# A change to a kernel

A Trainium2 kernel in raw Bass. Each change is traced through the code before it is run; then its result is given, and at the end why.

## The inputs

From the reference program:

~~~python
D_MODEL = 1024
BATCH = 1
SEQ = 256
DEPTH = 2
EPS = 1e-6
ROPE_THETA = 10000.0
NEG_INF = -1e30
D_FF = 2816
N_BRANCH = 3
MIX_WIDTH = 512
MLA_HEADS = 8
MLA_Q_RANK = 256
MLA_KV_RANK = 128
MLA_NOPE = 64
MLA_ROPE = 32
MLA_V = 64
MLA_QK = MLA_NOPE + MLA_ROPE
ATTN_BLOCK_Q = 128
GDN_HEADS = 4
GDN_DK = 128
GDN_DV = 128
GDN_CONV = 4
GDN_CHUNK = 64
MOBA_HEADS = 8
MOBA_DH = 64
MOBA_BLOCK = 256
MOBA_TOPK = 3
MOBA_QCHUNK = 64
IN_SPLITS = (
    MLA_Q_RANK,
    MLA_KV_RANK,
    MLA_ROPE,
    GDN_HEADS * GDN_DK,
    GDN_HEADS * GDN_DK,
    GDN_HEADS * GDN_DV,
    GDN_HEADS,
    GDN_HEADS,
    GDN_HEADS * GDN_DV,
    3 * MOBA_HEADS * MOBA_DH,
    N_BRANCH * D_MODEL,
)
D_IN = sum(IN_SPLITS)
SC_GROUPS = 8
SC_WIDTH = 512
SC_WIDTH_CONV = 3
CF_GROUPS = 8
CF_WIDTH = 512
CF_WIDTH_CONV = 31
EV_IN = 3 * SC_WIDTH + 2 * CF_WIDTH
EV_OUT_IN = SC_WIDTH + CF_WIDTH
LRU_HEADS = 8
LRU_WIDTH = 512
LRU_BLOCK = LRU_WIDTH // LRU_HEADS
LRU_CONV = 4
LRU_C = 8.0
def setup_inputs(seed=0):
    out = dict(first_inputs(seed))
    for name, value in second_inputs(seed + 1).items():
        if name != "x":
            out[name + "_2"] = value
    return out
def setup_inputs(seed=0):
    import zlib
    import numpy as np
    out = dict(_drawn_inputs(seed))
    spreads = {}
    factors = {'ffa_norm': 2.938,
     'mla_cq_norm': 8.0,
     'mla_ckv_norm': 8.0,
     'mla_q_norm': 8.0,
     'mla_k_norm': 8.0,
     'gdn_out_norm': 4.845,
     'moba_q_norm': 8.0,
     'moba_k_norm': 8.0,
     'ffb_norm': 3.761,
     'ev_cf_conv_b_2': 20.542,
     'ev_cf_ln_g_2': 21.388,
     'ev_cf_ln_b_2': 64.0,
     'od_lru_conv_b_2': 200.0,
     'od_lru_ba_2': 200.0,
     'od_lru_bx_2': 200.0,
     'od_q_norm_g_2': 143.672,
     'od_k_norm_g_2': 154.743,
     'ffn_conv_b_2': 64.0,
     'mix_norm_g_2': 2.86,
     'ffn_norm_g_2': 8.0,
     'od_lru_wa_2': 47.504,
     'od_lru_wx_2': 29.104,
     'od_lru_lam_2': 48.304,
     'od_lru_conv_w_2': 8.0}
    for name, (base, spread) in spreads.items():
        noise = np.random.default_rng([zlib.crc32(name.encode()), seed]).standard_normal(out[name].shape)
        drawn = base * np.exp(spread * noise) if base else spread * noise
        out[name] = jnp.asarray(drawn.astype(out[name].dtype))
    for name, factor in factors.items():
        out[name] = (out[name] * factor).astype(out[name].dtype)
    return out
~~~

## The kernel

This version passes the check below. Parts that the changes do not touch are left out, as marked.

~~~python
from contextlib import ExitStack
import numpy as np
import concourse.bass as bass
from concourse import mybir
F32 = mybir.dt.float32
F32R = mybir.dt.float32r
ACT = mybir.ActivationFunctionType
ALU = mybir.AluOpType
AX = mybir.AxisListType
PART = 128
TOK = 256
TT = TOK // PART
# ... lines 13 to 22 left out
AHEAD = SLOTS - 1
# ... lines 24 to 49 left out
    at, n = {}, 0
    def run(name, count):
        nonlocal n
        at[name] = n
# ... lines 54 to 117 left out
    at, n = {}, 0
    for name, width in items:
        at[name] = (n, n + width)
# ... lines 121 to 177 left out
    def at(self, l, step):
        return self.sem, l * len(self.steps) + self.steps[step] + 1
# ... lines 180 to 195 left out
DVE2_STEPS = ["cen0", "cen1", "lnvar", "lndiag", "ysc_lo0", "ysc_lo1", "yb0", "yb1", "o2_0", "o2_1", "o2_lo0", "o2_lo1", "lamz", "dg", "xc", "sp4", "xin", "gin", "dgcol", "m2", "dvark", "dk", "dvarq", "ylru", "ylru_lo"]
ACT2_STEPS = ["cf0", "cf1", "lnsq0", "lnsq1", "ysc_hi0", "ysc_hi1", "lnth0", "lnth1", "o2_hi0", "o2_hi1", "spe", "lgsq", "rth", "ith", "a", "tq", "gth", "mult", "ksq", "qsq", "kT", "qT", "ylru_hi"]
POOL2_STEPS = ["lnrs", "drsk", "drsq"]
def build(nc, stream, params, consts, late_in, x_in, out):
    with ExitStack() as ctx:
# ... lines 201 to 219 left out
        ps = ctx.enter_context(nc.psum_tensor("ps", [PART, 8, 512], F32))
# ... lines 221 to 225 left out
        hi_ready, split_ready, unit_used = sem("hi_ready"), sem("split_ready"), sem("unit_used")
# ... lines 227 to 248 left out
        PE, DV, AC, PO = pe_ev[0], dve_ev[0], act_ev[0], pool_ev[0]
        PE2, DV2 = Events(sem("pe_step2"), PE2_STEPS), Events(sem("dve_step2"), DVE2_STEPS)
# ... lines 251 to 257 left out
        lru_copy, dil_copy = sem("lru_copy"), sem("dil_copy")
# ... lines 259 to 281 left out
        def bank(b, lo=0, hi=512):
# ... lines 283 to 437 left out
        def _(act):
# ... lines 439 to 443 left out
            def split(u, j=0):
                if u >= UNITS:
                    return
                act.wait_ge(raw_loaded[u % RAW], 16 * (u // RAW + 1 + 2 * j))
                if u >= SLOTS:
                    act.wait_ge(unit_used, u - SLOTS + 1 + 6 * j)
                nc.scalar.activation(w_hi[:, u % SLOTS, :], raw[:, u % RAW, :], ACT.Copy).then_inc(hi_ready, 1)
# ... lines 451 to 773 left out
            def even():
# ... lines 775 to 803 left out
                for p in range(2):
                    act.wait_ge(*DV2.at(0, f"cen{p}"))
# ... lines 806 to 816 left out
                for p in range(2):
                    act.wait_ge(*DV2.at(0, f"yb{p}"))
# ... lines 819 to 821 left out
                for p in range(2):
                    act.wait_ge(*DV2.at(0, f"o2_{p}"))
                    nc.scalar.activation(a_hi[:, 12 + 2 * p:14 + 2 * p, :], o2[:, 4 + 2 * p:6 + 2 * p, :], ACT.Copy
                                         ).then_inc(*AC2.sig(0, f"o2_hi{p}"))
                for k in range(3, 8):
                    split(e0 + k + AHEAD)
            def odd():
                n0 = POS["lru_in"]
                split(n0 - 1 + AHEAD)
                for q in range(4):
                    split(n0 + 2 * q + AHEAD); split(n0 + 2 * q + 1 + AHEAD)
                act.wait_ge(*DV2.at(0, "lamz"))
                link(nc.scalar.activation(sc[:, 288:292], sc[:, 284:288], ACT.Abs))
                nc.scalar.activation(sc[:, 292:296], sc[:, 288:292], ACT.Exp, scale=-1.0).then_inc(*AC2.sig(0, "spe"))
                act.wait_ge(lru_copy, 4)
                nc.scalar.activation(gin, lg, ACT.Square).then_inc(*AC2.sig(0, "lgsq"))
                d0 = POS["dil_in"]
                def dil_split(*units):
                    for i in units:
                        split(d0 + i + AHEAD)
                act.wait_ge(rs_ready, NORMS - 1)
                def dil_evac(i):
                    g, n = DIL_ORDER[i], 4 if i < 4 else 2
                    act.wait_ge(unit_used, d0 + 4 * i + n)
                    b, w = DIL_BANK[i], 128 * n
                    for j in range(TT):
                        e = nc.scalar.activation(qkv[:, j, 512 * g:512 * g + w], bank(b + j, 0, w), ACT.Copy, scale=sc[:, 4 + j:5 + j])
                    e.then_inc(dil_copy, 1)
                def squares(i, copied):
                    act.wait_ge(dil_copy, copied)
                    nc.scalar.activation(dsq[i], dil[i], ACT.Square).then_inc(*AC2.sig(0, i + "sq"))
                for o, b, bias, step in ((thr, 2, "lru_ba", "r"), (thi, 4, "lru_bx", "i")):
                    act.wait_ge(*PE2.at(0, step))
                    for i in range(4):
                        q = nc.scalar.activation(o[:, i, :], bank(b + i // 2, (i % 2) * TOK, (i % 2 + 1) * TOK), ACT.Tanh,
                                                 scale=0.5, bias=half(bias, i))
                    q.then_inc(*AC2.sig(0, step + "th"))
                dil_split(0)
                act.wait_ge(*DV2.at(0, "sp4"))
                act.wait_ge(*AC2.at(0, "rth"))
                for i in range(4):
                    k = sc[:, 296 + i:297 + i]
                    q = nc.scalar.activation(aa[:, i, :], thr[:, i, :], ACT.Exp, scale=k, bias=k)
                q.then_inc(*AC2.sig(0, "a"))
                dil_split(1)
                for i in range(4):
                    k = sc[:, 296 + i:297 + i]
                    q = nc.scalar.activation(tqb[:, i, :], thr[:, i, :], ACT.Tanh, scale=k, bias=k)
                q.then_inc(*AC2.sig(0, "tq"))
                dil_split(2)
                act.wait_ge(*DV2.at(0, "gin"))
                nc.scalar.activation(gin, gin, ACT.Tanh, scale=0.7978845608028654).then_inc(*AC2.sig(0, "gth"))
                dil_split(3)
                dil_evac(0)
                act.wait_ge(*DV2.at(0, "m2"))
                nc.scalar.activation(thr, thr, ACT.Sqrt).then_inc(*AC2.sig(0, "mult"))
                dil_split(4, 5, 6, 7)
                dil_evac(1)
                squares("k", 2)
                dil_split(8, 9, 10, 11)
                dil_evac(2)
                squares("q", 3)
                act.wait_ge(*PE2.at(0, "kT"))
                nc.scalar.activation(flat(kTd), ps[:, 3:6, :], ACT.Copy, scale=dgain).then_inc(*AC2.sig(0, "kT"))
                act.wait_ge(*PE2.at(0, "qT"))
                nc.scalar.activation(flat(qTd), ps[:, 0:3, :], ACT.Copy).then_inc(*AC2.sig(0, "qT"))
                dil_split(12)
                def d_exps(h):
                    p = h % 2
                    act.wait_ge(d_nmax, h + 1)
                    s = sc[:, 304 + 16 * p:320 + 16 * p]
                    for g in range(DG):
                        rs = [drs["q"][:, 12 * j + DH * g + h:12 * j + DH * g + h + 1] for j in range(TT)]
                        nc.scalar.activation(Pd[p][:, g, 0:128], bank(3 * p + g, 0, 128), ACT.Exp, bias=s[:, 0:1],
                                             scale=rs[0], accum_out=s[:, 2 + g:3 + g])
                        q = nc.scalar.activation(Pd[p][:, g, 128:384], bank(3 * p + g, 128, 384), ACT.Exp, bias=s[:, 1:2],
                                                 scale=rs[1], accum_out=s[:, 5 + g:6 + g])
                    q.then_inc(d_exp, 1)
                def od_split(k):
                    split(POS["od_out"] + k + AHEAD)
                dil_split(13)
# ... lines 903 to 924 stand in the diff
                od_split(5)
            def d_turned(h):
                act.wait_ge(d_ptps, h + 1)
                nc.scalar.activation(PTd[h % 2], ps[:, 3 * (h % 2):3 * (h % 2) + 3, 0:384], ACT.Copy).then_inc(d_pt, 1)
            def d_high(pair):
                act.wait_ge(d_o, pair + 1)
                nc.scalar.activation(a_hi[:, 12 + pair, :], bank(6, TOK * pair, TOK * (pair + 1)), ACT.Copy).then_inc(d_hi, 1)
            t, F = 0, 0
            for l in range(DEPTH):
                ffn_norm(t, ("ffa", l)); t += 1
                ffn(POS["ffa", l], F); F += FT
                act.wait_ge(params_loaded, 32)
                mix_norm(l, t); t += 1
                mixer(l)
                ffn_norm(t, ("ffb", l)); t += 1
                if l:
                    lo, hi = HALVED["cfconv"]
                    for j in range(TAP_STEP):
                        act.dma_start(wrep[TAP_ROWS * j:TAP_ROWS * (j + 1), :, :],
                                      params[:, lo:hi].rearrange("(q c) n -> c q n", c=TAP_ROWS)).then_inc(taps_loaded, 16)
                ffn(POS["ffb", l], F); F += FT
            for i, mix in enumerate((even, odd)):
                ffn_norm(t, ("mix2", i)); t += 1
                mix()
                if i == 0:
                    act.dma_start(late, late_in).then_inc(late_loaded, 16)
                ffn_norm(t, ("ffn2", i)); t += 1
                ffn(POS["ffn", i], F, conv=True); F += FT
        @block.gpsimd
        def _(pool):
            chain = [0]
            nc.gpsimd.memset(nhalf[:], -0.5).then_inc(pool_chain, 1)
            pool.wait_ge(pool_chain, 1)
            def rsqrt(o, i):
                n = i.shape[1]
                return nc.gpsimd.tensor_tensor(o, i, nhalf[:, 0:n], ALU.pow)
            def norm(t):
                pool.wait_ge(var_ready, t + 1)
                rsqrt(sc[:, 4:6], sc[:, 2:4]).then_inc(rs_ready, 1)
            def mixer(l):
                pool.wait_ge(*DV.at(l, "cvar"))
                rsqrt(sc[:, 228:232], sc[:, 224:228]).then_inc(*PO.sig(l, "crs"))
                pool.wait_ge(*DV.at(l, "gvar"))
                rsqrt(sc[:, 112:128], sc[:, 128:144]).then_inc(*PO.sig(l, "grs"))
                pool.wait_ge(*AC.at(l, "AT"))
                for m in range(1, LEVELS - 1):
                    if m >= 3:
                        pool.wait_ge(*PE.at(l, ("U", m - 2)))
                    nc.gpsimd.tensor_tensor(ATMh[m % 2], ATh, each(const("mt", (m - 1) * 64, 64), 8), ALU.mult
                                            ).then_inc(*PO.sig(l, ("ATM", m)))
                    if m == 3:
                        pool.wait_ge(*DV.at(l, "mobavar"))
                        rsqrt(sc[:, 192:224], sc[:, 160:192]).then_inc(*PO.sig(l, "mobars"))
                pool.wait_ge(*DV.at(l, "ovar"))
                rsqrt(sc[:, 152:160], sc[:, 144:152]).then_inc(*PO.sig(l, "ors"))
                pool.wait_ge(*DV.at(l, "mlavark"))
                rsqrt(sc[:, 208:224], sc[:, 176:192]).then_inc(*PO.sig(l, "mlarsk"))
                pool.wait_ge(*DV.at(l, "mlavarq"))
                rsqrt(sc[:, 192:208], sc[:, 160:176]).then_inc(*PO.sig(l, "mlarsq"))
            t = 0
            for l in range(DEPTH):
                norm(t); t += 1
                norm(t); t += 1
                mixer(l)
                norm(t); t += 1
            n_taps = 4 * TAP_STEP * TAP_GROUPS
            pool.wait_ge(mix_ready, 4 * DEPTH)
            nc.gpsimd.memset(wcomp, 0.0).then_inc(taps_set, 1)
            pool.wait_ge(taps_loaded, 16 * TAP_STEP)
            pool.wait_ge(taps_set, 1)
            for j in range(TAP_STEP):
                r, m = slice(TAP_ROWS * j, TAP_ROWS * (j + 1)), len(range(j, CFK, TAP_STEP))
                for i in range(4):
                    o = wcomp[r, TAP_STEP * TAP_GROUPS * i:TAP_STEP * TAP_GROUPS * (i + 1)].rearrange("p (q g) -> p q g", g=TAP_GROUPS)
                    nc.gpsimd.tensor_copy(o[:, :, 0:m], wrep[r, :, CFK * i + j:CFK * (i + 1):TAP_STEP]).then_inc(taps_set, 1)
            pool.wait_ge(taps_set, 1 + 4 * TAP_STEP)
            for c in range(4):
                part = slice(n_taps // 4 * c, n_taps // 4 * (c + 1))
                nc.gpsimd.tensor_tensor(wtap[:, part, :], each(const("rows"), n_taps // 4), over(wcomp[:, part], TAP_ROWS), ALU.mult
                                        ).then_inc(taps_set, 1)
            norm(t); t += 1
            pool.wait_ge(*DV2.at(0, "lnvar"))
# ... lines 1007 to 1009 left out
            for i in "kq":
                pool.wait_ge(*DV2.at(0, f"dvar{i}"))
# ... lines 1012 to 1014 left out
        def _(dve):
# ... lines 1016 to 1026 left out
            def split(u, j=0):
                if u >= UNITS:
                    return
                dve.wait_ge(hi_ready, u + 1 + 6 * j)
                V.tensor_tensor(w_lo[:, u % SLOTS, :], raw[:, u % RAW, :], w_hi[:, u % SLOTS, :], ALU.subtract
                                ).then_inc(split_ready, 1)
# ... lines 1033 to 1594 left out
            def even(t):
# ... lines 1596 to 1638 left out
                def short_low(q):
                    dve.wait_ge(*AC2.at(0, f"ysc_hi{q}"))
                    V.tensor_tensor(a_lo[:, 8 + 2 * q:10 + 2 * q, :], o2[:, 2 * q:2 * q + 2, :], a_hi[:, 8 + 2 * q:10 + 2 * q, :],
                                    ALU.subtract).then_inc(*DV2.sig(0, f"ysc_lo{q}"))
# ... lines 1643 to 1652 left out
                for i in range(4):
                    e = V.scalar_tensor_tensor(cf[:, i, :], bank(4, 0, TOK), -1.0 / 512, cf[:, i, :], ALU.mult, ALU.add)
                    if i % 2:
                        e.then_inc(*DV2.sig(0, f"cen{i // 2}"))
# ... lines 1657 to 1663 left out
                V.tensor_scalar(sc[:, 278:280], bank(5, 0, 2), 1.0 / 512, EPS, ALU.mult, ALU.add).then_inc(*DV2.sig(0, "lnvar"))
# ... lines 1665 to 1667 left out
                V.tensor_scalar(diag[:, 128:256], ident, sc[:, 277:278], None, ALU.mult).then_inc(*DV2.sig(0, "lndiag"))
# ... lines 1669 to 1674 left out
                for p in range(2):
                    for i in (2 * p, 2 * p + 1):
                        n[i] = tick(V.scalar_tensor_tensor(cf[:, i, :], cf[:, i, :], half("lng", i), bank(4, 0, TOK), ALU.mult, ALU.mult))
                    for i in (2 * p, 2 * p + 1):
                        need(n[i])
                        e = V.tensor_scalar(cf[:, i, :], cf[:, i, :], half("lnb", i), None, ALU.add)
                        if i % 2:
                            e.then_inc(*DV2.sig(0, f"yb{p}"))
# ... lines 1683 to 1686 left out
                for p in range(2):
                    dve.wait_ge(*AC2.at(0, f"lnth{p}"))
                    V.scalar_tensor_tensor(flat(o2[:, 4 + 2 * p:6 + 2 * p, :]), flat(lnth[:, 2 * p:2 * p + 2, :]), 1.0,
                                           flat(cf[:, 2 * p:2 * p + 2, :]), ALU.add, ALU.mult).then_inc(*DV2.sig(0, f"o2_{p}"))
                for p in range(2):
                    dve.wait_ge(*AC2.at(0, f"o2_hi{p}"))
                    V.tensor_tensor(a_lo[:, 12 + 2 * p:14 + 2 * p, :], o2[:, 4 + 2 * p:6 + 2 * p, :], a_hi[:, 12 + 2 * p:14 + 2 * p, :],
                                    ALU.subtract).then_inc(*DV2.sig(0, f"o2_lo{p}"))
                for k in range(2, 7):
                    split(POS["ev_out"] + k + AHEAD)
            def odd(t):
                n0 = POS["lru_in"]
                link(V.memset(lx[:, :, 0:LK - 1], 0.0))
                V.tensor_scalar(sc[:, 284:288], whole("lam", 0, 4), -1.0, None, ALU.mult).then_inc(*DV2.sig(0, "lamz"))
                token_factors(t, n0, orow, False)
                V.tensor_tensor(diag[:, 0:DD], whole("dilq", 0, DD), whole("dilk", 0, DD), ALU.mult)
                V.tensor_tensor(diag[:, DD:2 * DD], whole("dilq", 0, DD), whole("dilk", 0, DD), ALU.mult).then_inc(*DV2.sig(0, "dg"))
                n = [0] * 4
                for q in range(4):
# ... lines 1706 to 1710 left out
                    if q < 2:
                        dve.wait_ge(lru_copy, q + 1)
                        for k in range(LK):
                            for i in (2 * q, 2 * q + 1):
# ... lines 1715 to 1720 left out
                                if (k, i) == (LK - 1, 3):
                                    e.then_inc(*DV2.sig(0, "xc"))
                                else:
                                    n[i] = tick(e)
                d0 = POS["dil_in"]
                dve.wait_ge(*AC2.at(0, "spe"))
                sp = sc[:, 296:300]
                log1p(sc[:, 292:296], sp, sc[:, 248:252], sc[:, 256:260], sc[:, 264:268])
                link(V.scalar_tensor_tensor(sp, sc[:, 284:288], 0.0, sp, ALU.max, ALU.add))
                V.tensor_scalar(sp, sp, -4.0, None, ALU.mult).then_inc(*DV2.sig(0, "sp4"))
                split(d0 + AHEAD)
                dve.wait_ge(*AC2.at(0, "ith"))
                V.scalar_tensor_tensor(flat(thi), flat(thi), 1.0, flat(xc), ALU.add, ALU.mult).then_inc(*DV2.sig(0, "xin"))
                dve.wait_ge(*AC2.at(0, "lgsq"))
                link(V.tensor_scalar(flat(gin), flat(gin), 0.044715, 1.0, ALU.mult, ALU.add))
                V.tensor_tensor(flat(gin), flat(gin), flat(lg), ALU.mult).then_inc(*DV2.sig(0, "gin"))
                split(d0 + 1 + AHEAD)
                dve.wait_ge(*PE2.at(0, "dgT"))
                V.tensor_copy(dgain, bank(1, 0, 1)).then_inc(*DV2.sig(0, "dgcol"))
                split(d0 + 2 + AHEAD)
                dve.wait_ge(*AC2.at(0, "tq"))
                link(V.tensor_tensor(flat(thr), flat(aa), flat(aa), ALU.mult))
                link(V.scalar_tensor_tensor(flat(tqb), flat(thr), 1.0, flat(tqb), ALU.add, ALU.mult))
                V.tensor_scalar(flat(thr), flat(tqb), -1.0, 2.0 ** -100, ALU.mult, ALU.max).then_inc(*DV2.sig(0, "m2"))
                split(d0 + 3 + AHEAD)
                dve.wait_ge(*AC2.at(0, "gth"))
                tick(V.scalar_tensor_tensor(flat(gin), flat(gin), 1.0, flat(lg), ALU.add, ALU.mult))
                for i in range(4, 8):
                    split(d0 + i + AHEAD)
                def variances(i):
                    dve.wait_ge(*AC2.at(0, i + "sq"))
                    link(V.tensor_reduce(dss[i], flat(dsq[i]).rearrange("p (a b) -> p a b", b=DD), AX.X, ALU.add))
                    V.tensor_scalar(dss[i], dss[i], 1.0 / DD, EPS, ALU.mult, ALU.add).then_inc(*DV2.sig(0, f"dvar{i}"))
                variances("k")
                split(d0 + 8 + AHEAD)
                dve.wait_ge(*AC2.at(0, "mult"))
                link(V.scalar_tensor_tensor(flat(tqb), flat(tqb), -2.0 ** -100, flat(thr), ALU.is_le, ALU.mult))
                dve.wait_ge(*DV2.at(0, "xin"))
                link(V.scalar_tensor_tensor(flat(thi), flat(thi), 0.5, flat(tqb), ALU.mult, ALU.mult))
                for i in range(4):
                    scan = tick(V.tensor_tensor_scan(tqb[:, i, :], aa[:, i, :], thi[:, i, :], 0.0, ALU.mult, ALU.add))
                dve.wait_ge(*PO2.at(0, "drsk"))
                for j in range(TT):
                    r = dil["k"][:, j, :].rearrange("p (a b) -> p a b", b=DD)
                    e = V.tensor_tensor(r, r, over(drs["k"][:, 12 * j:12 * j + 12], DD), ALU.mult)
                e.then_inc(*DV2.sig(0, "dk"))
                split(d0 + 9 + AHEAD)
                variances("q")
                for i in range(10, 13):
                    split(d0 + i + AHEAD)
                rq = drs["q"]
                def dmax(h):
                    p = h % 2
                    dve.wait_ge(d_scores, h + 1)
                    s, mx = sc[:, 304 + 16 * p:320 + 16 * p], sc[:, 336 + 8 * p:344 + 8 * p]
                    v = ps[:, 3 * p:3 * p + 3, 0:384]
                    link(V.tensor_tensor(v, v, dneg, ALU.add))
                    V.tensor_reduce(mx[:, 0:3], v[:, :, 0:128], AX.X, ALU.max)
                    link(V.tensor_reduce(mx[:, 3:6], v[:, :, 128:384], AX.X, ALU.max))
                    if h == 0:
                        dve.wait_ge(*PO2.at(0, "drsq"))
                        link(V.tensor_scalar(rq, rq, DD ** -0.5, None, ALU.mult))
                    m = mx[:, 0:6].rearrange("p (t g) -> p t g", t=TT)
                    link(V.tensor_tensor(m, m, rq.rearrange("p (t g h) -> p t g h", t=TT, h=DH)[:, :, :, h], ALU.mult))
                    link(V.tensor_reduce(mx[:, 6:8], m, AX.X, ALU.max))
                    V.tensor_scalar(s[:, 0:2], mx[:, 6:8], -1.0, None, ALU.mult).then_inc(d_nmax, 1)
                def dnorm(h):
                    p = h % 2
                    dve.wait_ge(d_exp, h + 1)
                    s, rec = sc[:, 304 + 16 * p:320 + 16 * p], sc[:, 312 + 16 * p:316 + 16 * p]
                    link(V.tensor_reduce(rec[:, 0:2], s[:, 2:8].rearrange("p (a b) -> p a b", b=3), AX.X, ALU.add))
                    link(V.reciprocal(rec[:, 2:4], rec[:, 0:2]))
                    tick(V.tensor_scalar(Pd[p][:, :, 0:128], Pd[p][:, :, 0:128], rec[:, 2:3], None, ALU.mult))
                    V.tensor_scalar(Pd[p][:, :, 128:384], Pd[p][:, :, 128:384], rec[:, 3:4], None, ALU.mult).then_inc(d_p, 1)
                def part(j):
                    dve.wait_ge(unit_used, POS["od_out"] + j + 1)
                    for q in range(TT):
                        v = x[:, q, TOK * j:TOK * (j + 1)]
                        e = V.tensor_tensor(v, bank(7, q * TOK, (q + 1) * TOK), v, ALU.add)
                        if q:
                            e.then_inc(part_read, 1)
                        else:
                            tick(e)
                def od_split(k):
# ... lines 1805 to 1836 stand in the diff
                dve.wait_ge(d_hi, pair + 1)
                V.tensor_tensor(a_lo[:, 12 + pair, :], bank(6, TOK * pair, TOK * (pair + 1)), a_hi[:, 12 + pair, :], ALU.subtract).then_inc(d_lo, 1)
            split(0)
            for c in range(KC):
                gained_low(0, c, ("ffa", 0))
            split(1)
            split(2)
            square_sums()
            for u in range(3, AHEAD):
                split(u)
            dve.wait_ge(consts_loaded, 16)
            t, F = 0, 0
            for l in range(DEPTH):
                t += 1
                ffn(POS["ffa", l], F, t - 1); F += FT
                if l == 0:
                    dve.wait_ge(params_loaded, 32)
                    V.tensor_scalar(par[:, 0:N_HALVED], par[:, 0:N_HALVED], 0.5, None, ALU.mult).then_inc(halved, 1)
                    dve.wait_ge(halved, 1)
                update(t, POS["ffa", l] + 3 * FT, 1.0)
                mix_norm(l, t); t += 1
                mixer(l)
                update(t, POS["out", l] + 8, 0.5, ("ffb", l))
                t += 1
                ffn(POS["ffb", l], F, t - 1); F += FT
                update(t, POS["ffb", l] + 3 * FT, 1.0, ("ffa", l + 1) if l == 0 else ("mix2", 0))
            for i, (mix, end) in enumerate(((even, POS["ev_out"] + 8), (odd, POS["od_out"] + 6))):
                mix(t); t += 1
                update(t, end, 1.0, ("ffn2", i))
                t += 1
                ffn(POS["ffn", i], F, t - 1, conv=True); F += FT
                if i == 0:
                    update(t, POS["ffn", i] + 3 * FT, 1.0, ("mix2", 1))
                else:
                    store(t, POS["ffn", i] + 3 * FT)
        @block.tensor
        def _(pe):
            def mm(o, a, b, start=True, stop=True, **k):
                return nc.tensor.matmul(o, a, b, start=start, stop=stop, **k)
            def first_stat():
                pe.wait_ge(consts_set, 1)
                pe.wait_ge(consts_loaded, 16)
                pe.wait_ge(sq_sum, 1)
                for q in range(2):
                    for j in range(TT):
                        i = mm(bank(5, j, j + 1), ssum[:, q, 128 * j:128 * j + 128], ones[:, 0:1], start=(q == 0 and j == 0),
                               stop=(q == 1), skip_group_check=True)
                i.then_inc(stat_ready, 1)
            def first_turn():
                pe.wait_ge(consts_loaded, 16)
                for i in range(4):
                    n, j = i // TT, i % TT
                    for c in range(4):
                        e = nc.tensor.transpose(bank(i, 128 * c, 128 * c + 128), x_feat[:, 4 * n + c, 128 * j:128 * j + 128], ident)
                    e.then_inc(x_turned, 1)
            def turn_x(t, banks):
                for n in range(2):
                    pe.wait_ge(x_ready, 4 * (t - 1) + 2 * n + 2)
                    for c in range(4 * n, 4 * n + 4):
                        for j in range(TT):
                            o = turned_at(c, banks)[:, 128 * j:128 * j + 128]
                            e = nc.tensor.transpose(o, x[:, j, 128 * c:128 * c + 128], ident)
                        e.then_inc(turned, 1)
            def ffn_spread(t):
                pe.wait_ge(diag_ready, t + 1)
                mm(bank(5, 0, TOK), ones[:], diag[:]).then_inc(bc_ready, 1)
            def mix_spread(l, t):
                pe.wait_ge(xg_copied, 8 * l + 8)
                pe.wait_ge(diag_ready, t + 1)
                mm(bank(7, 0, TOK), ones[:], diag[:]).then_inc(bc_ready, 1)
            def fm(u, o, j=0, t=None, middle=None):
                s = u % SLOTS
                pe.wait_ge(split_ready, u + 1 + 6 * j)
                for k in range(KC):
                    if t is not None:
                        pe.wait_ge(h_ready, 8 * t + k + 1)
                    if middle and k == KC // 2:
                        middle()
                    w = slice(k * 128, (k + 1) * 128)
# ... lines 1916 to 2066 left out
            def attention(l, kind, q, k, v, lead):
# ... lines 2068 to 2077 left out
                def turn(j):
                    g = n0 + j
                    pe.wait_ge(p_ready, g + 1)
                    for e in range(2):
                        for b in range(3):
                            i = nc.tensor.transpose(bank(2 + e, 128 * b, 128 * b + 128), Pb[g % 2][:, e, 128 * b:128 * b + 128], ident)
                    i.then_inc(pt_ps, 1)
# ... lines 2085 to 2100 left out
                for j in range(4):
# ... lines 2102 to 2107 left out
                    turn(j)
# ... lines 2109 to 2308 left out
            def even(t):
# ... lines 2310 to 2355 left out
                pe.wait_ge(*DV2.at(0, "lndiag"))
                mm(bank(4, 0, TOK), ones[:], diag[:]).then_inc(*PE2.sig(0, "lnbc"))
                pe.wait_ge(pair_read, 8)
                pe.wait_ge(*DV2.at(0, "ysc_lo0"))
                km_tokens(POS["ev_out"], 8, True, False)
                km_tokens(POS["ev_out"] + 1, 9, False, False)
                pe.wait_ge(*DV2.at(0, "ysc_lo1"))
                km_tokens(POS["ev_out"] + 2, 10, False, False)
                km_tokens(POS["ev_out"] + 3, 11, False, False)
                for k in range(4, 8):
                    pe.wait_ge(*DV2.at(0, f"o2_lo{(k - 4) // 2}"))
                    km_tokens(POS["ev_out"] + k, 8 + k, False, k == 7)
            def odd(t):
# ... lines 2369 to 2374 left out
                d0 = POS["dil_in"]
                def dil_units(i, first=0, count=4):
                    b = DIL_BANK[i]
                    for n in range(first, first + count):
                        if i < 4:
                            tm(d0 + 4 * i + n, b, 512, 2, 2 * n, n == 0, n == 3)
                        else:
                            tm(d0 + 16 + n, b, 256, 4, 4 * n, n == 0, n == 1)
                pe.wait_ge(*DV2.at(0, "xc"))
                pe.wait_ge(late_loaded, 16)
                for name, b, step in (("wa", 2, "r"), ("wx", 4, "i")):
                    lo = LATE[name][0]
                    for i in range(4):
                        e = mm(bank(b + i // 2, (i % 2) * TOK, (i % 2 + 1) * TOK), late[:, lo + 128 * i:lo + 128 * i + 128], xc[:, i, :])
                    e.then_inc(*PE2.sig(0, step))
                pe.wait_ge(*DV2.at(0, "dg"))
                nc.tensor.transpose(bank(1, 0, 128), diag[:, 0:128], ident).then_inc(*PE2.sig(0, "dgT"))
                pe.wait_ge(lru_copy, 3)
                dil_units(0)
                pe.wait_ge(lru_copy, 4)
                pe.wait_ge(*AC2.at(0, "rth"))
                dil_units(1)
                pe.wait_ge(*DV2.at(0, "dgcol"))
                dil_units(2)
                pe.wait_ge(dil_copy, 1)
                dil_units(3, 0, 1)
                def turned(qk, step):
                    for c in range(6):
                        for tt in range(2):
                            o = (c % 2) * TOK + 128 * tt
                            e = nc.tensor.transpose(bank(3 * qk + c // 2, o, o + 128),
                                                    qkv[:, tt, DW * qk + 128 * c:DW * qk + 128 * c + 128], ident)
                    e.then_inc(*PE2.sig(0, step))
                pe.wait_ge(*DV2.at(0, "dk"))
                pe.wait_ge(*AC2.at(0, "ith"))
                pe.wait_ge(dil_copy, 2)
                turned(1, "kT")
                pe.wait_ge(dil_copy, 3)
                turned(0, "qT")
                dil_units(3, 1, 1)
                pe.wait_ge(*AC2.at(0, "qT"))
                def scores(pair):
                    if pair:
                        pe.wait_ge(d_pt, 2)
                    for g in range(DG):
                        for n, r in enumerate(hrow):
                            mm(bank(3 * n + g, 0, 128), qTd[r, 2 * g + pair, 0:128], kTd[r, 2 * g + pair, 0:128])
                        for n, r in enumerate(hrow):
                            e = mm(bank(3 * n + g, 128, 384), qTd[r, 2 * g + pair, 128:256], kTd[r, 2 * g + pair, :])
                            if g == DG - 1:
                                e.then_inc(d_scores, 1)
                def turn(h):
                    pe.wait_ge(d_p, h + 1)
                    for g in range(DG):
                        for b in range(3):
                            e = nc.tensor.transpose(bank(3 * (h % 2) + g, 128 * b, 128 * b + 128),
                                                    Pd[h % 2][:, g, 128 * b:128 * b + 128], ident)
                    e.then_inc(d_ptps, 1)
                def pv(pair):
                    pe.wait_ge(d_pt, 2 * pair + 2)
                    o = [ps[r, 6, TOK * pair:TOK * (pair + 1)] for r in hrow]
                    def vd(tt, g, n):
                        lo = 2 * DW + 64 * (4 * g + 2 * pair + n)
                        return qkv[:, tt, lo:lo + 64]
                    for g in range(DG):
                        for n in range(2):
                            mm(o[n], vd(0, g, n), PTd[n][:, g, 0:256], start=(g == 0), stop=False, skip_group_check=True)
                        for n in range(2):
                            e = mm(o[n][:, 128:256], vd(1, g, n), PTd[n][:, g, 256:384], start=False, stop=(g == DG - 1),
                                   skip_group_check=True)
                    e.then_inc(d_o, 1)
                def part(j):
                    u = POS["od_out"] + j
                    if j:
                        pe.wait_ge(part_read, j)
                    s = u % SLOTS
                    pe.wait_ge(split_ready, u + 1)
                    for tt in range(TT):
                        o, tk = bank(7, tt * TOK, (tt + 1) * TOK), slice(128 * tt, 128 * tt + 128)
                        for k in range(4):
                            w = slice(k * 256, k * 256 + 256)
                            mm(o, a_hi[:, 8 + k, tk], w_hi[:, s, w], start=(k == 0), stop=False)
                            mm(o, a_hi[:, 8 + k, tk], w_lo[:, s, w], start=False, stop=False)
                            e = mm(o, a_lo[:, 8 + k, tk], w_hi[:, s, w], start=False, stop=(k == 3))
# ... lines 2459 to 2481 stand in the diff
            t, F = 0, 0
            for l in range(DEPTH):
                ffn(POS["ffa", l], F, t); F += FT; t += 1
                mixer(l, t); t += 1
                ffn(POS["ffb", l], F, t); F += FT; t += 1
            for i, mix in enumerate((even, odd)):
                mix(t); t += 1
                ffn(POS["ffn", i], F, t); F += FT; t += 1
def kernel(**inputs):
    import concourse.bacc as bacc
    from concourse.bass_utils import run_bass_kernel_spmd as run
    a = {k: np.asarray(v) for k, v in inputs.items()}
    stream = np.zeros((UNITS, PART, UC), np.float32)
    def fm(u, w):
        n = w.shape[1] // 128
        stream[u:u + n] = w.reshape(8, 128, n, 128).transpose(2, 1, 0, 3).reshape(n, 128, UC)
    def tm(u, w, kts=2):
        n, c = w.shape[0] // (128 * kts), w.shape[1]
        stream[u:u + n].reshape(n, 128, kts, UC // kts)[:, :, :, :c] = w.reshape(n, kts, 128, c).transpose(0, 2, 1, 3)
    def km(u, w):
        stream[u:u + w.shape[0] // 128] = w.reshape(-1, 128, DM)
    def ffn(u, gate, up, down):
        g = np.empty((3 * FT, 128, UC), np.float32)
        gt, ut = (w.reshape(8, 128, FT, 128).transpose(2, 1, 0, 3).reshape(FT, 128, UC) for w in (gate, up))
        dt = down.reshape(FT, 128, DM)
        g[0], g[1] = gt[0], ut[0]
        g[2:3 * FT - 1:3], g[3:3 * FT - 1:3], g[4:3 * FT - 1:3], g[3 * FT - 1] = gt[1:], ut[1:], dt[:-1], dt[-1]
        stream[u:u + 3 * FT] = g
    for l in range(DEPTH):
        for n in ("ffa", "ffb"):
            w = a[n + "_w_in"][l]
            ffn(AT[n, l], w[:, :FF], w[:, FF:], a[n + "_w_out"][l])
        cuts = np.cumsum([QR, KVR, LR, 512, 512, 512, GH, GH, 512, 1536])
        cq, ckv, kr, gq, gk, gv, gb, ga, gz, m, gl = np.split(a["w_in"][l], cuts, axis=1)
        tm(AT["small", l], np.concatenate([cq, ckv, kr, gb, ga], 1))
        fm(AT["gdn", l], np.concatenate([gq, gk, gv], 1))
        fm(AT["z", l], gz)
        for i in range(3):
            tm(AT["moba", l] + 4 * i, m[:, 512 * i:512 * i + 512])
        for i in range(3):
            fm(AT["gates_" + "abc"[i], l], gl[:, 1024 * i:1024 * i + 1024])
        uq, ukv = a["mla_w_uq"][l], a["mla_w_ukv"][l]
        tm(AT["up", l], uq[:, :512])
        tm(AT["up", l] + 1, uq[:, 512:])
        stream[AT["up", l] + 2] = ukv.reshape(128, LH, 2, 64).transpose(0, 2, 1, 3).reshape(128, UC)
        b = a["w_branch"][l].reshape(3, 4, 128, 4, 256).transpose(3, 0, 2, 1, 4).reshape(12, 128, UC)
        stream[AT["branch", l]:AT["branch", l] + 12] = b
        km(AT["out", l], a["w_out"][l])
        ffn(AT["ffn", l], a["ffn_w_gate_2"][l], a["ffn_w_up_2"][l], a["ffn_w_down_2"][l])
    scb, scc, scx, cfa, cfg = (w.reshape(DM, 4, 128) for w in np.split(a["ev_w_in_2"][0], 5, axis=1))
    fm(AT["ev_in"], np.stack([cfa, cfg], 2).reshape(DM, 1024))
    fm(AT["ev_in"] + 8, np.stack([scc, scx], 2).reshape(DM, 1024))
    fm(AT["ev_in"] + 16, scb.reshape(DM, 512))
    km(AT["ev_out"], a["ev_w_out_2"][0])
    od = a["od_w_in_2"][0]
    fm(AT["lru_in"], od[:, :1024])
    for i in range(4):
        tm(AT["dil_in"] + 4 * i, od[:, 1024 + 512 * i:1536 + 512 * i])
    tm(AT["dil_in"] + 16, od[:, 3072:], 4)
    km(AT["od_out"], a["od_w_out_2"][0])
    params = np.zeros((PART, N_HALVED + N_WHOLE), np.float32)
    def put(name, v, where=WHOLE, base=N_HALVED):
        lo, hi = where[name]
        params[:, base + lo:base + hi] = v
    def feat(v):
        return np.moveaxis(v.reshape(*v.shape[:-1], -1, 128), -1, 0)
    halved = lambda name, v: put(name, v, HALVED, 0)
    taps = lambda v: np.swapaxes(feat(v), 1, 2).reshape(128, -1)
    for l in range(DEPTH):
        halved(("gconv", l), taps(a["gdn_conv"][l]))
        halved(("gout", l), a["gdn_out_norm"][l][:, None])
        halved(("fconv", l), taps(np.concatenate([a["ffn_conv_w_2"][l], a["ffn_conv_b_2"][l][None]])))
        for n, k in (("ffa", "ffa_norm"), ("mix", "mix_norm"), ("ffb", "ffb_norm"), ("mix2", "mix_norm_g_2"),
                     ("ffn2", "ffn_norm_g_2")):
            put((n, l), feat(a[k][l]))
        put(("cgain", l), feat(np.concatenate([a["mla_cq_norm"][l], a["mla_ckv_norm"][l]])))
        for n, k in (("mlaq", "mla_q_norm"), ("mlak", "mla_k_norm"), ("mobaq", "moba_q_norm"), ("mobak", "moba_k_norm"),
                     ("alog", "gdn_a_log"), ("dtb", "gdn_dt_bias")):
# ... lines 2560 to 2586 left out
~~~

## The check

Each version is built for the chip and then run in the instruction-level simulator with its race detector on. The run must end, and the outputs must be finite and agree with the reference within bounds. A version can fail by a data race, a semaphore race, a deadlock, NaN or inf, wrong values, a read of memory that it has not written, or a refusal by the build. The simulator fills memory that was never written with NaN and refuses most reads of bytes that still belong to an earlier tile. The race detector takes semaphore waits and drains, with what follows from them, as order. Queue order serves between TensorE's matmuls and transposes, except in the row-tile case below; on another engine it does not order a compute instruction's write after an earlier compute instruction's read, whatever the distance. It also counts as data races, when nothing orders them, two engines on one PSUM bank and 32-partition quadrant, reads included; two matmuls from different row tiles of one tiling mode into one bank and quadrant; and two Pool instructions in which different Q7 cores both read or both write the same 16 partitions, the cores being counted from each operand's start partition. A wait on an engine's compute instruction covers its earlier compute instructions. Most reads of SBUF or PSUM bytes last written under another tensor's name are refused, padding included.

## Change 1, to the kernel above

~~~diff
--- before.py
+++ after.py
@@ -903,22 +903,23 @@
                 d_exps(0)
                 dil_evac(3)
                 d_exps(1)
+                dil_split(14)
                 d_turned(0)
-                dil_split(14, 15)
                 act.wait_ge(*DV2.at(0, "ylru"))
                 nc.scalar.activation(a_hi[:, 8:12, :], thi, ACT.Copy).then_inc(*AC2.sig(0, "ylru_hi"))
+                d_turned(1)
+                dil_split(15)
+                dil_evac(4)
                 dil_split(16)
-                d_turned(1)
-                dil_split(17)
-                dil_evac(4)
-                od_split(0)
                 d_exps(2)
                 d_high(0)
                 d_exps(3)
+                d_turned(2)
+                dil_split(17)
+                od_split(0)
+                d_turned(3)
                 od_split(1)
-                d_turned(2)
                 od_split(2)
-                d_turned(3)
                 od_split(3)
                 d_high(1)
                 od_split(4)
@@ -1805,32 +1806,32 @@
                     split(POS["od_out"] + k + AHEAD)
                 dve.wait_ge(late_loaded, 16)
                 dmax(0)
-                split(d0 + 13 + AHEAD)
                 dmax(1)
                 dnorm(0)
+                split(d0 + 13 + AHEAD)
                 need(scan)
                 V.scalar_tensor_tensor(flat(thi), flat(gin), 0.5, flat(tqb), ALU.mult, ALU.mult).then_inc(*DV2.sig(0, "ylru"))
                 dnorm(1)
                 split(d0 + 14 + AHEAD)
-                split(d0 + 15 + AHEAD)
                 dve.wait_ge(*AC2.at(0, "ylru_hi"))
                 V.tensor_tensor(a_lo[:, 8:12, :], thi, a_hi[:, 8:12, :], ALU.subtract).then_inc(*DV2.sig(0, "ylru_lo"))
+                split(d0 + 15 + AHEAD)
+                dmax(2)
+                part(0)
+                dmax(3)
+                d_low(0)
+                dnorm(2)
                 split(d0 + 16 + AHEAD)
-                dmax(2)
+                part(1)
+                dnorm(3)
                 split(d0 + 17 + AHEAD)
-                dmax(3)
+                part(2)
                 od_split(0)
-                dnorm(2)
-                part(0)
-                d_low(0)
-                dnorm(3)
                 od_split(1)
-                part(1)
+                part(3)
                 od_split(2)
-                part(2)
+                d_low(1)
                 od_split(3)
-                d_low(1)
-                part(3)
                 od_split(4)
                 dve.wait_ge(part_read, 4)
             def d_low(pair):
@@ -2459,23 +2460,23 @@
                     e.then_inc(unit_used, 1)
                 scores(0)
                 dil_units(3, 2, 2)
-                turn(0)
                 pe.wait_ge(dil_copy, 4)
                 dil_units(4, 0, 1)
+                turn(0)
                 turn(1)
+                dil_units(4, 1, 1)
                 scores(1)
-                dil_units(4, 1, 1)
+                pe.wait_ge(*DV2.at(0, "ylru_lo"))
+                part(0)
                 pe.wait_ge(dil_copy, 5)
                 pv(0)
-                pe.wait_ge(*DV2.at(0, "ylru_lo"))
-                part(0)
+                part(1)
                 turn(2)
-                part(1)
+                part(2)
                 turn(3)
                 pe.wait_ge(d_lo, 1)
-                part(2)
+                part(3)
                 pv(1)
-                part(3)
                 km_tokens(POS["od_out"] + 4, 12, True, False)
                 pe.wait_ge(d_lo, 2)
                 km_tokens(POS["od_out"] + 5, 13, False, True)
~~~

### Trace

1. The hunks, in order.
 - ACT, `odd`: moves `dil_split(14..17)`, `d_turned(1..3)`, `dil_evac(4)` and `od_split(0)`. It touches banks 0–5 (`PTd` copies), the dil 4 banks, `qkv`, `w_hi`, `dil_copy`, `d_pt` and `hi_ready`.
 - DVE, `odd`: moves splits 13 and 15–17, `dmax(2)`, `dmax(3)`, `dnorm(2)`, `dnorm(3)`, `part(0..3)`, `d_low` and `od_split`. It touches, among others, `w_lo`, `a_lo`, `x`, banks 0–7, `split_ready`, `d_lo` and `part_read`.
 - PE, `odd`: moves `turn(0)` behind `dil_units(4, 0, 1)`, `dil_units(4, 1, 1)` ahead of `scores(1)`, `part(0)` ahead of `pe.wait_ge(dil_copy, 5)`, and `part(1..3)` earlier. It touches banks 0–7.

2. Split arithmetic. `split(d0 + k + AHEAD)` with `AHEAD = SLOTS - 1` waits on `unit_used >= d0 + k`, so units through d0+k-1 are used. `POS["od_out"]` is taken as d0+18: 16 units plus 2. SLOTS is left out, but DVE runs `split(0)`, `split(1)`, `split(2)` before `range(3, AHEAD)`, and a later first `split` takes unit AHEAD, so AHEAD is at least 3.

3. Does the new ACT or DVE order stall? Take AHEAD = 3, the tightest value.
 - Units 14 and 15 need splits 11 and 12, which precede `dmax(0)`.
 - Unit 16 needs split 13, now after `dnorm(0)`. That needs only `d_exps(0)`, which comes from `scores(0)`.
 - Unit 17 needs split 14. ACT issues it after `d_exps(1)`, DVE after `dnorm(1)`; neither needs unit 17.
 - `part(0)`, unit 18, needs split 15: ACT after `d_turned(1)`, DVE after `ylru_lo`. Both follow from `turn(1)`, which PE has issued.
 
 These close.

4. Middle and last trips.
 - `part(1)` needs split 16, behind `dnorm(2)`, hence `d_exps(2)`, hence `scores(1)`, already issued. `d_low(0)` needs `d_high(0)`, hence `pv(0)`, ahead of PE `part(1)`.
 - `part(2)` needs split 17: ACT waits in `d_turned(2)` for `turn(2)`, which is ahead of `part(2)`.
 - `part(3)` needs `od_split(0)`, which follows DVE `part(2)`; `part_read` 3 comes from there too.
 - `d_high(1)` sits behind `od_split(3)`, which waits for `part(2)`; `d_low(1)` then comes after `pv(1)`.
 
 A larger AHEAD only makes the splits earlier. No cycle appears.

5. Which banks does dil 4 use? `DIL_BANK` is left out. `dil_evac(4)` reads `bank(b + j, 0, w)` with w = 128 * 2 = 256 and j = 0, 1. `dil_units(4, 0, 1)` now runs between `scores(0)` and `turn(0)`. The scores hold columns 0–383 of banks 0–5 (`bank(3 * n + g, 128, 384)`), and `dmax` and `d_exps` are still using them. Two adjacent banks with columns 0–255 free can only be 6 and 7. `pe.wait_ge(dil_copy, 4)` just ahead agrees, since it waits for dil 3's evacuation. In the prior order, too, this group began with the head scores live. So b = 6, and j = 1 is bank 7.

6. Does `part(0)` collide with that read? PE `part` writes `bank(7, tt * TOK, (tt + 1) * TOK)`, starting at column 0 with `start=(k == 0)`. The ACT read of bank 7 signals `dil_copy` 5 through `e.then_inc(dil_copy, 1)`. The wait for 5 now follows `part(0)`. Remaining waits ahead of `part(0)`, the nearest of them each tested as a possible order:
 - `ylru_lo`: DVE after `ylru_hi`, which ACT issues before `dil_evac(4)`.
 - `scores(1)`: `d_pt` 2, from `d_turned(1)`, also before `dil_evac(4)`.
 - `split_ready` for unit 18: with AHEAD = 3 this is split 15, whose ACT half also precedes `dil_evac(4)`; a larger AHEAD makes it earlier.
 - `part_read`: `if j:` skips it for j = 0.
 
 None reaches `dil_evac(4)`. In the other direction, `dil_evac(4)` waits for `unit_used` d0+18, which PE's `dil_units(4, 1, 1)` gives before `part(0)`. Write and read are therefore unordered on bank 7, all four quadrants. The Trainium skill's PSUM page says a TensorE write against a ScalarE read of one bank and quadrant is a collision that the hardware does not arbitrate. Here `part(0)` can also overwrite dil 4 values not yet copied to `qkv`.

7. Remaining places. `pv(0)` writes bank 6 after the `dil_copy` 5 wait, so that half closes. `part(1)` waits for `part_read` 1, so bank 7 against DVE's read closes. `scores(1)` overwrites banks 0–5 only after both `d_turned(0)` and `d_turned(1)`, by `d_pt` 2. `Pd` written by `d_exps(2)` needs `scores(1)`, which PE issues after `turn(0)` and `turn(1)`; its completion covers them.

8. Forecast: the waits form no cycle, and new operands are legal because only the order moved. The missing order is certain on every schedule: PE `part(0)` writes bank 7 while ACT `dil_evac(4)` may still read it. The race detector should report this; wrong dil values would be the secondary effect.

Verdict before the run: it fails with a data race (chance of passing: 4 in 100).

### Result

The version failed with a data race.

~~~text
PsumBankConflict: PSUM bank conflict (core 0): PE WRITE(ps) and the earlier Activation READ(ps) both use PSUM bank 7, partitions 0-31, and nothing orders them: the earlier instruction is Activation instruction #1421 and engine PE is only synchronized with Activation instructions through #1418.
Prior Instruction I-3105 : ACT Activation out=[dt.float32@arena_set+7440:[[13184, 128], [1, 256]]] in=[dt.float32@ps_set+3584:[[4096, 128], [1, 256]], 0, dt.float32@sc_set+5:[[512, 128], [1, 1]], 0] func=ActivationFunctionType.Copy  update:S[dil_copy]++1
Current Instruction I-15014 :  PE Matmult wait:S[split_ready]>=543 out=[dt.float32@ps_set+3584:[[4096, 128], [1, 256]]] in=[dt.float32r@w_hi_set+2048:[[6144, 128], [1, 256]], dt.float32r@a_both_set+4096:[[10240, 128], [1, 128]]] start_tensor_calc=True stop_tensor_calc=False tile_size=(128, 128) tile_position=(0, 0) 
~~~

## Trying a fix

Step 6 found this fault: Activation instruction #1421 is the `dil_evac(4)` read of bank 7, and the PE matmul waiting for `split_ready` 543 is `part(0)`. PE is synchronized only through #1418. `pe.wait_ge(dil_copy, 5)` must precede `part(0)`; there it still covers `pv(0)`.

~~~diff
--- before.py
+++ after.py
@@ -2468,6 +2468,6 @@
                 scores(1)
                 pe.wait_ge(*DV2.at(0, "ylru_lo"))
+                pe.wait_ge(dil_copy, 5)
                 part(0)
-                pe.wait_ge(dil_copy, 5)
                 pv(0)
                 part(1)
~~~

The fifth `dil_copy` increment comes from the bank 7 copy, so `part(0)` starts only after both reads. The new risk is a cycle, but `dil_evac(4)` needs `unit_used` d0+18, which `dil_units(4, 1, 1)` gives earlier on PE, and `d_turned(1)`, which needs only `turn(1)`. Nothing ahead of that evacuation needs `part(0)`. Later parts keep `part_read`; a hidden fault in left-out lines remains possible, though passing is likely. Chance of passing: 91 in 100.

The patched version passed the check.

The run confirms that the moved wait orders `part(0)` after both `dil_evac(4)` copies without a deadlock; the patched version was not run on a chip. It cures the fault, giving up overlap of `part(0)` with those copies. Moving `dil_evac(4)` above `d_turned(1)` would also order them, through `d_pt` 2 (untried).

## Why change 1 failed

The deciding rule is in the check and in the PSUM page of the Trainium skill: a TensorE write and a ScalarE read of one bank and quadrant must be ordered. The page reports a hardware error and wrong read data on overlap, so a chip is exposed too (not run).

Before the change, `pe.wait_ge(dil_copy, 5)` and `pv(0)` stood ahead of `part(0)`. That increment sits on the j = 1 copy, the last of the two reads, so the old order protected both.

The trace in hindsight. Step 6 decided it: it tested the nearest waits ahead of `part(0)` and found that none reaches `dil_evac(4)`. Step 5 rested on the left-out `DIL_BANK`, inferring banks 6 and 7; the message confirms bank 7 for j = 1. Steps 3 and 4 took AHEAD = 3 because SLOTS is left out. The message gives a `w_hi` row of 6144, which at 1024 per unit is 6 slots and AHEAD = 5: `part(0)` then needs split 13, earlier than the 15 assumed, as step 6 allowed for. The patched version's run ended, which settles the doubt over a wait cycle. Wrong dil values, the secondary effect forecast in step 8, were not shown by any run.

To carry over. When a block is moved ahead of a semaphore wait, find which accesses to the block's bytes, or to its PSUM banks and quadrants, that wait covered, and check whether what is left before the block still orders it after them.
